# Regrouped semaphore allocation, a simpler weight-slab matmul helper, and retimed delta-rule steps among the projection quarters

A Trainium2 kernel in raw Bass, reviewed for correctness before it was run.

## The reference

~~~python
import math
import jax, jax.numpy as jnp
from jax import lax
import numpy as np
D_MODEL = 2048
BATCH = 1
SEQ = 256
DEPTH = 1
MIX_WIDTH = D_MODEL
DN_WIDTH = MIX_WIDTH // 2
DN_HEAD_DIM = 128
DN_HEADS = DN_WIDTH // DN_HEAD_DIM
POOL_WIDTH = MIX_WIDTH - DN_WIDTH
POOL_WINDOWS = (2, 4, 8, 16)
POOL_GROUPS = len(POOL_WINDOWS)
POOL_GROUP_DIM = POOL_WIDTH // POOL_GROUPS
SHORT_CONV = 4
CHUNK = 64
D_FF = 5632
FFN_CONV = 3
EPS = 1e-6
IN_WIDTH = 4 * DN_WIDTH + 2 * DN_HEADS + POOL_WIDTH
kernel_name = "hybrid_gdn_pool_convffn"
def rms_norm(x, w):
    xf = x.astype(jnp.float32)
    y = xf * lax.rsqrt(jnp.mean(xf * xf, axis=-1, keepdims=True) + EPS)
    return (y * w.astype(jnp.float32)).astype(x.dtype)
def l2norm(x):
    return x * lax.rsqrt(jnp.sum(x * x, axis=-1, keepdims=True) + EPS)
def causal_dwconv(x, w, b=None):
    K = w.shape[0]
    S = x.shape[1]
    xp = jnp.pad(x, ((0, 0), (K - 1, 0), (0, 0)))
    y = w[0] * xp[:, :S]
    for j in range(1, K):
        y = y + w[j] * xp[:, j:j + S]
    if b is not None:
        y = y + b
    return y
def chunk_gated_delta_rule(q, k, v, beta, g):
    B, H, S, dk = q.shape
    dv = v.shape[-1]
    n = S // CHUNK
    q = q * (dk ** -0.5)
    rs = lambda t: t.reshape(B, H, n, CHUNK, *t.shape[3:])
    q, k, v, beta, g = rs(q), rs(k), rs(v), rs(beta), rs(g)
    g = jnp.cumsum(g, axis=-1)
    k_beta = k * beta[..., None]
    v_beta = v * beta[..., None]
    idx = jnp.arange(CHUNK)
    causal = idx[:, None] >= idx[None, :]
    strict = idx[:, None] > idx[None, :]
    decay = jnp.exp(jnp.where(causal, g[..., :, None] - g[..., None, :], -jnp.inf))
    L = jnp.where(strict, jnp.einsum('bhncd,bhnmd->bhncm', k_beta, k) * decay, 0.0)
    eye = jnp.eye(CHUNK, dtype=q.dtype)
    rhs = jnp.concatenate([v_beta, k_beta * jnp.exp(g)[..., None]], axis=-1)
    sol = lax.linalg.triangular_solve(L + eye, rhs, left_side=True, lower=True, unit_diagonal=True)
    value, k_cum = sol[..., :dv], sol[..., dv:]
    qk = jnp.einsum('bhncd,bhnmd->bhncm', q, k) * decay
    q_g = q * jnp.exp(g)[..., None]
    k_tail = k * jnp.exp(g[..., -1:] - g)[..., None]
    g_last = jnp.exp(g[..., -1])
    xs = tuple(jnp.moveaxis(t, 2, 0) for t in (qk, q_g, k_tail, value, k_cum, g_last))
    def step(state, inp):
        qk_c, qg_c, kt_c, v_c, kc_c, gl_c = inp
        v_new = v_c - jnp.einsum('bhcd,bhde->bhce', kc_c, state)
        o = jnp.einsum('bhcd,bhde->bhce', qg_c, state) + jnp.einsum('bhcm,bhme->bhce', qk_c, v_new)
        state = state * gl_c[..., None, None] + jnp.einsum('bhcd,bhce->bhde', kt_c, v_new)
        return state, o
    state0 = jnp.zeros((B, H, dk, dv), dtype=q.dtype)
    _, o = lax.scan(step, state0, xs)
    return jnp.moveaxis(o, 0, 2).reshape(B, H, S, dv)
def multiscale_pool(u, pool_w, pool_scale):
    B, S, _ = u.shape
    uf = u.astype(jnp.float32).reshape(B, S, POOL_GROUPS, POOL_GROUP_DIM)
    csum = jnp.cumsum(uf, axis=1)
    pos = jnp.arange(1, S + 1, dtype=jnp.float32)[None, :, None]
    pooled = []
    for gi, w in enumerate(POOL_WINDOWS):
        c = csum[:, :, gi]
        prev = jnp.pad(c, ((0, 0), (w, 0), (0, 0)))[:, :S]
        pooled.append((c - prev) / jnp.minimum(pos, float(w)) - uf[:, :, gi])
    d = jnp.stack(pooled, axis=2)
    y = jnp.einsum('bsgc,gcd->bsgd', d, pool_w.astype(jnp.float32)).reshape(B, S, POOL_WIDTH)
    return (y * pool_scale.astype(jnp.float32)).astype(u.dtype)
def hybrid_layer(x, norm1_w, w_in, conv_qkv_w, a_log, dt_bias, out_norm_w, pool_w, pool_scale,
                 w_out, norm2_w, w_up, conv_ffn_w, conv_ffn_b, w_down):
    B, S, _ = x.shape
    f32 = jnp.float32
    h = rms_norm(x, norm1_w)
    proj = h @ w_in
    cuts = [3 * DN_WIDTH, 4 * DN_WIDTH, 4 * DN_WIDTH + DN_HEADS, 4 * DN_WIDTH + 2 * DN_HEADS]
    qkv, z, beta_logit, a_logit, u = jnp.split(proj, cuts, axis=-1)
    qkv = jax.nn.silu(causal_dwconv(qkv, conv_qkv_w))
    q, k, v = jnp.split(qkv, 3, axis=-1)
    to_heads = lambda t: t.reshape(B, S, DN_HEADS, DN_HEAD_DIM).transpose(0, 2, 1, 3).astype(f32)
    q = l2norm(to_heads(q))
    k = l2norm(to_heads(k))
    v = to_heads(v)
    beta = jax.nn.sigmoid(beta_logit.astype(f32)).transpose(0, 2, 1)
    g = (-jnp.exp(a_log.astype(f32)) *
         jax.nn.softplus(a_logit.astype(f32) + dt_bias.astype(f32))).transpose(0, 2, 1)
    o = chunk_gated_delta_rule(q, k, v, beta, g).transpose(0, 2, 1, 3)
    o = rms_norm(o, out_norm_w) * jax.nn.silu(z.reshape(B, S, DN_HEADS, DN_HEAD_DIM).astype(f32))
    o_dn = o.reshape(B, S, DN_WIDTH).astype(x.dtype)
    o_pool = multiscale_pool(u, pool_w, pool_scale)
    x = x + jnp.concatenate([o_dn, o_pool], axis=-1) @ w_out
    h = rms_norm(x, norm2_w)
    up = causal_dwconv(h @ w_up, conv_ffn_w, conv_ffn_b)
    gate, val = jnp.split(up, 2, axis=-1)
    x = x + (jax.nn.silu(gate) * val) @ w_down
    return x
def setup_inputs(seed: int = 0) -> dict:
    key = jax.random.key(seed)
    ks = jax.random.split(key, 17)
    nrm = lambda k, shape, s: jax.random.normal(k, shape, dtype=jnp.float32) * s
    L = DEPTH
    dt = jnp.exp(jax.random.uniform(ks[5], (L, DN_HEADS), minval=math.log(1e-3), maxval=math.log(0.1)))
    return {
        "x": nrm(ks[0], (BATCH, SEQ, D_MODEL), 1.0),
        "norm1_w": 1.0 + nrm(ks[1], (L, D_MODEL), 0.02),
        "w_in": nrm(ks[2], (L, D_MODEL, IN_WIDTH), D_MODEL ** -0.5),
        "conv_qkv_w": nrm(ks[3], (L, SHORT_CONV, 3 * DN_WIDTH), SHORT_CONV ** -0.5),
        "a_log": jnp.log(jax.random.uniform(ks[4], (L, DN_HEADS), minval=1.0, maxval=16.0)),
        "dt_bias": dt + jnp.log(-jnp.expm1(-dt)),
        "out_norm_w": 1.0 + nrm(ks[6], (L, DN_HEAD_DIM), 0.02),
        "pool_w": nrm(ks[7], (L, POOL_GROUPS, POOL_GROUP_DIM, POOL_GROUP_DIM), POOL_GROUP_DIM ** -0.5),
        "pool_scale": 1.0 + nrm(ks[8], (L, POOL_WIDTH), 0.02),
        "w_out": nrm(ks[9], (L, MIX_WIDTH, D_MODEL), MIX_WIDTH ** -0.5),
        "norm2_w": 1.0 + nrm(ks[10], (L, D_MODEL), 0.02),
        "w_up": nrm(ks[11], (L, D_MODEL, 2 * D_FF), D_MODEL ** -0.5),
        "conv_ffn_w": nrm(ks[12], (L, FFN_CONV, 2 * D_FF), FFN_CONV ** -0.5),
        "conv_ffn_b": nrm(ks[13], (L, 2 * D_FF), 0.01),
        "w_down": nrm(ks[14], (L, D_FF, D_MODEL), D_FF ** -0.5),
        "final_norm_w": 1.0 + nrm(ks[15], (D_MODEL,), 0.02),
    }
def reference(x, norm1_w, w_in, conv_qkv_w, a_log, dt_bias, out_norm_w, pool_w, pool_scale,
              w_out, norm2_w, w_up, conv_ffn_w, conv_ffn_b, w_down, final_norm_w):
    for l in range(DEPTH):
        x = hybrid_layer(x, norm1_w[l], w_in[l], conv_qkv_w[l], a_log[l], dt_bias[l], out_norm_w[l],
                         pool_w[l], pool_scale[l], w_out[l], norm2_w[l], w_up[l], conv_ffn_w[l],
                         conv_ffn_b[l], w_down[l])
    return rms_norm(x, final_norm_w)
_drawn_inputs = setup_inputs
def setup_inputs(seed=0):
    import zlib
    import numpy as np
    out = dict(_drawn_inputs(seed))
    spreads = {}
    factors = {'norm1_w': 3.317,
     'out_norm_w': 24.589,
     'pool_scale': 20.493,
     'norm2_w': 13.902,
     'conv_ffn_b': 27.463,
     'final_norm_w': 7.525}
    for name, (base, spread) in spreads.items():
        noise = np.random.default_rng([zlib.crc32(name.encode()), seed]).standard_normal(out[name].shape)
        drawn = base * np.exp(spread * noise) if base else spread * noise
        out[name] = __import__('jax').numpy.asarray(drawn.astype(out[name].dtype))
    for name, factor in factors.items():
        out[name] = (out[name] * factor).astype(out[name].dtype)
    return out
~~~

## The kernel before

This version passed the check below.

Parts that the change does not touch are left out, as marked.

~~~python
from contextlib import ExitStack
import concourse.bass as bass
from concourse import mybir
F32 = mybir.dt.float32
F32R = mybir.dt.float32r
ALU = mybir.AluOpType
ACT = mybir.ActivationFunctionType
P = 128
EPS = 1e-6
PAD = 3
LEVELS = (2, 4, 8, 16, 32)
WINDOWS = (2, 4, 8, 16)
C_NM = 0
C_CAUSAL = C_NM + 6 * P
C_EYE2 = C_CAUSAL + 64
C_TRI = C_EYE2 + 64
C_HALF = C_TRI + P
C_BLOCK = C_HALF + 64
C_COUNT = C_HALF + 2 * P
C_IDENT = C_COUNT + 64
C_ONES = C_IDENT + P
C_ALL = C_ONES + P
# ... lines 23 to 42 left out
def hybrid_layer(nc, x, norm1_w, w_in, conv_qkv_w, a_log, dt_bias, out_norm_w, pool_w, pool_scale,
                 w_out, norm2_w, w_up, conv_ffn_w, conv_ffn_b, w_down, final_norm_w, table, out):
    SEQ, D = x.shape[1], x.shape[2]
    HEADS = a_log.shape[1]
    DN = HEADS * P
    FF = w_down.shape[1]
    KD = D // P
    KF = FF // P
    TT = SEQ // P
    PAIRS, CHUNKS = HEADS // 2, SEQ // 64
    J = PAIRS * CHUNKS
    QSCALE = float(P) ** -0.5
    assert (SEQ, D, HEADS, FF) == (256, 2048, 8, 5632)
    OUT_B, UP_B, DOWN_B = 10, 14, 36
    DOWN_U, DOWN_T = 4 * DOWN_B, 4 * DOWN_B
    DOWN_STEPS = KF // 4
    PASSES = KD // 4
    IN_COLS = [512 * i for i in range(6)] + [4 * DN + 2 * HEADS + 512 * i for i in range(2)] \
# ... lines 61 to 65 left out
    with ctx:
        def sb(name, shape, dt=F32, where=ctx):
            return where.enter_context(nc.sbuf_tensor(name, shape, dt))
        def sem(name):
            return ctx.enter_context(nc.semaphore(name))
        ps = ctx.enter_context(nc.psum_tensor("ps", [P, 8, 512], F32))
# ... lines 72 to 93 left out
        vnew = sb("vnew", [P, PAIRS, 2, P], F32, phase_a)
        gates = sb("gates", [P, 16 * 14 + 16], F32, phase_a)
        sq_acc = sb("sq_acc", [P, 2], F32, phase_a)
        phase_a.close()
        fact = sb("fact", [P, KF, 512], F32R)
        gb = sb("gb", [P, 4, SEQ])
        xtok = scr[:, 0:2, :]
        h32 = scr[:, 0:2, :].rearrange("p a (t n) -> p (a t) n", n=SEQ)
        staged = scr[:, 2, 0:768].rearrange("p (i n) -> p i n", n=P)
        w_log = scr[:, 2, 1024:1280].rearrange("p (k n) -> p k n", n=16)
        lg = scr[0:16, 3, 0:256]
        lgd = scr[0:16, 3, 512:1024].rearrange("p (c d n) -> p c d n", c=CHUNKS, d=2)
        sqx = scr[:, 3, :]
        LT, Tm, TT_, X_ = (scr[:, i, :].rearrange("p (j n) -> p j n", n=P) for i in range(4))
        vb, kg, ktail = LT, Tm, X_
        sq_q, sq_k = scr[:, 3, :], scr[:, 2, :]
        diag_g = scr[:, 1, 0:1024].rearrange("p (j n) -> p j n", n=64)
        diag_b = scr[:, 1, 1024:2048].rearrange("p (j n) -> p j n", n=64)
        bdec = scr[:, 3, 0:1024].rearrange("p (j n) -> p j n", n=64)
        decay = dt_s[:, :].rearrange("p (j n) -> p j n", n=64)
        S = dt_s[:, :].rearrange("p (h n) -> p h n", n=P)
        diag_q, diag_eq = masked[:, 0:8].rearrange("p a n -> p (a n)").rearrange("p (j n) -> p j n", n=64), \
            masked[:, 8:16].rearrange("p a n -> p (a n)").rearrange("p (j n) -> p j n", n=64)
        win = masked[:, 0:8].rearrange("p a n -> p (a n)").rearrange("p (b k n) -> p b k n", b=2, k=2)
        qT, kT = qkv[:, 0], qkv[:, 1]
        by_problem = qkv[:, :, :, :].rearrange("p k h n -> p k (h n)").rearrange(
            "p k (j c h n) -> p (k j) c h n", j=PAIRS, c=CHUNKS, h=2)
        W = qkv[:, 1].rearrange("p h n -> p (h n)").rearrange("p (j h c) -> p j h c", j=J, h=2)
        oT = qkv[:, 2]
        pw = zT[:, :, :].rearrange("p h n -> p (h n)").rearrange("p (g k n) -> p g k n", g=4, k=2)
        rdiag = scr[:, 3, 1024:1280].rearrange("p (a n) -> p a n", n=P)
        sq_o = scr[:, 1, :].rearrange("p (c n) -> p c n", n=P)
        diag_o = scr[:, 3, :].rearrange("p (i n) -> p i n", n=P)
        def gcol(i, n=16):
            return gates[:, 16 * i:16 * i + n]
        g_in, g_beta, g_g = gates[:, 0:32], gcol(2), gcol(3)
        g_t1, g_t2, g_sum, g_eg, g_kt, g_nbeg = gcol(4), gcol(5), gcol(6, 64), gcol(10), gcol(11), gcol(12)
        g_cum, g_tot = g_sum[:, 0:16], g_sum[:, 16:32]
        g_last = g_sum[:, 32:64].rearrange("p (h j) -> p h j", h=2)
        al8, dt8 = gates[:, 208:216], gates[:, 216:224]
        g_t3 = gates[:, 224:240]
        g_norm = sumsq[:, 0:32]
        g_rq, g_rk, g_qs, g_brk, g_eq, g_ro = (sumsq[:, 16 * i:16 * i + 16] for i in range(6))
        N1, N2, NF, PSC, ONW, CB, CW, QW = 0, 16, 32, 48, 56, 57, 145, 409
        def col(n):
            return cols[:, n:n + 1]
        def over(ap, n):
            return ap.unsqueeze(2).to_broadcast([ap.shape[0], ap.shape[1], n])
        def times(ap, n):
            return ap.unsqueeze(1).to_broadcast([ap.shape[0], n, ap.shape[1]])
        def js(p):
            return slice(CHUNKS * p, CHUNKS * p + CHUNKS)
        def hs(p):
            return slice(2 * p, 2 * p + 2)
        def pbank(p, n):
            return ps[:, 4 + p, :].rearrange("p (c n) -> p c n", n=n)
        HALF = (slice(0, 64), slice(64, 128))
        raw_loaded = [sem("raw_loaded0"), sem("raw_loaded1")]
        hi_split, lo_split = sem("hi_split"), sem("lo_split")
        slabs = sem("slabs")
        copied = sem("copied")
        evacuated = sem("evacuated")
        tapped = sem("tapped")
        tap1, tap2 = sem("tap1"), sem("tap2")
        convolved = sem("convolved")
        silu_done = sem("silu_done")
        product = sem("product")
        product_hi, product_lo = sem("product_hi"), sem("product_lo")
        residual = sem("residual")
        squared, summed = sem("squared"), sem("summed")
        normed = sem("normed")
        act_hi, act_lo = sem("act_hi"), sem("act_lo")
        rstd_ready, sums_ready, root_ready = sem("rstd_ready"), sem("sums_ready"), sem("root_ready")
        x_loaded = [sem("x_loaded0"), sem("x_loaded1")]
        ident_loaded, ones_loaded, cst_loaded, norms_loaded, par_loaded, pool_w_loaded = (
            sem(n) for n in ("ident_loaded", "ones_loaded", "cst_loaded", "norms_loaded", "par_loaded", "pool_w_loaded"))
        x_turned, x_copied_act, x_copied_dve = sem("x_turned"), sem("x_copied_act"), sem("x_copied_dve")
        par_turned, cols_ready = sem("par_turned"), sem("cols_ready")
        x_squared, x_root, x_rstd, x_diag, rstd_rows = sem("x_squared"), sem("x_root"), sem("x_rstd"), sem("x_diag"), sem("rstd_rows")
        filled = sem("filled")
        zeroed = sem("zeroed")
        logits, logits_copied, logits_twice, logits_turned = sem("logits"), sem("logits_copied"), sem("logits_twice"), sem("logits_turned")
        gate_chain, minus_abs, gate_exp, gate_log, log_decay = sem("gate_chain"), sem("minus_abs"), sem("gate_exp"), sem("gate_log"), sem("log_decay")
        decay_sums, decay_summed, decay_exps, gates_ready = sem("decay_sums"), sem("decay_summed"), sem("decay_exps"), sem("gates_ready")
        diag_ready = sem("diag_ready")
        qk_turned, qk_sq, qk_root, qk_inv, norm_cols = (sem(n) for n in ("qk_turned", "qk_sq", "qk_root", "qk_inv", "norm_cols"))
        decay_rows, decay_diff, decay_bound, decay_exp, decay_ready, beta_decay, q_row, q_decay = (
            sem(n) for n in ("decay_rows", "decay_diff", "decay_bound", "decay_exp", "decay_ready", "beta_decay", "q_row", "q_decay"))
        kq, lt_ready, qkt_ready, qg_rows, qg_ready = (sem(n) for n in ("kq", "lt_ready", "qkt_ready", "qg_rows", "qg_ready"))
        tt_part, tt_first, t_turned, t_first = sem("tt_part"), sem("tt_first"), sem("t_turned"), sem("t_first")
        l_masked, lx, lx_copied, tlt, t_joined, t_back, tt_copied = (
            sem(n) for n in ("l_masked", "lx", "lx_copied", "tlt", "t_joined", "t_back", "tt_copied"))
        k_decayed = sem("k_decayed")
        k_tok, k_scaled, v_tok, v_scaled, w_prod, w_copied = (
            sem(n) for n in ("k_tok", "k_scaled", "v_tok", "v_scaled", "w_prod", "w_copied"))
        v_prod, v_copied, so_prod, s_ready, o_copied = (sem(n) for n in ("v_prod", "v_copied", "so_prod", "s_ready", "o_copied"))
        o_turned, o_sq, o_root, o_inv, o_diag, o_row, o_normed, o_gated, o_hi, o_lo = (
            sem(n) for n in ("o_turned", "o_sq", "o_root", "o_inv", "o_diag", "o_row", "o_normed", "o_gated", "o_hi", "o_lo"))
        pool_chain, pooled, pool_prod, pool_out, pool_hi, pool_lo = (
            sem(n) for n in ("pool_chain", "pooled", "pool_prod", "pool_out", "pool_hi", "pool_lo"))
        scaled = sem("scaled")
        y_weighted, y_turned, stored = sem("y_weighted"), sem("y_turned"), sem("stored")
        y_kept = [sem("y_kept_act"), sem("y_kept_dve")]
        y_scaled = [sem("y_scaled_act"), sem("y_scaled_dve")]
        def halves(t, slot, h):
            return t[:, slot, :].rearrange("p (k n) -> p k n", k=4)[:, :, 256 * h:256 * h + 256]
        SCHEDULE = {4: ("decay_rows", 0), 8: ("q_row", 0), 10: ("kq", 0), 12: ("qg_rows", 0), 13: ("first", 0)}
        for l in range(len(LEVELS)):
            SCHEDULE[15 + 3 * l], SCHEDULE[16 + 3 * l] = ("lx", l), ("join", l)
            if l < len(LEVELS) - 1:
                SCHEDULE[17 + 3 * l] = ("turn", l)
        SCHEDULE.update({32: ("k_tok", 0), 34: ("v_tok", 0), 36: ("w", 0)})
        for c, q in enumerate((38, 41, 44, 48)):
            SCHEDULE[q], SCHEDULE[q + 2] = ("values", c), ("outputs", c)
        SCHEDULE.update({52: ("mixer", 0), 54: ("o_sums", 0), 55: ("mix_split", 0), 58: ("o_rows", 0), 59: ("mix_split", 1)})
        QUARTERS = 64
        def pass_bank(d):
            return 4 if d % 2 == 0 else 0
        def y_piece(g, t):
            return xT[:, 4 * g + 2 * t:4 * g + 2 * t + 2, :].rearrange("p a n -> p (a n)")
        PIECES = [(0, 1, 1), (0, 0, 0), (1, 0, 1), (1, 1, 1), (2, 0, 0), (2, 1, 1), (3, 0, 0), (3, 1, 1)]
        block = ctx.enter_context(nc.Block())
        @block.sync
        def _(sp):
            for t in range(TT):
                sp.dma_start(xtok[:, t, :], x2[P * t:P * t + P, :]).then_inc(x_loaded[t], 16)
            for r, v, k in [(N1, norm1_w[0], 16), (N2, norm2_w[0], 16), (NF, final_norm_w, 16), (PSC, pool_scale[0], 8),
                            (ONW, out_norm_w[0], 1)]:
                sp.dma_start(staged[r:r + k, 0, :], v.rearrange("(t p) -> t p", p=P)).then_inc(norms_loaded, 16)
            def load(u, slot, src, first=False):
                if not first:
                    sp.wait_ge(lo_split, 2 * (u - 1))
                sp.dma_start(raw[:, slot, :].rearrange("p (k n) -> p k n", k=4),
                             src.rearrange("(k p) n -> p k n", p=P)).then_inc(raw_loaded[slot], 16)
            def load_block(b, w, c0, order=(0, 1, 2, 3)):
                for i, r in enumerate(order):
                    load(4 * b + i, i % 2, w[512 * r:512 * r + 512, bass.ds(c0, 512)])
            for i in range(2):
                load(i, i, w_in2[512 * i:512 * i + 512, 0:512], first=True)
            sp.dma_start(w_log, w_in2[:, 4 * DN:4 * DN + 2 * HEADS].rearrange("(k p) n -> p k n", p=P)).then_inc(par_loaded, 16)
            sp.dma_start(staged[0:88, 1, :], conv_ffn_b[0].rearrange("(t p) -> t p", p=P)).then_inc(par_loaded, 16)
            for t in range(3):
                sp.dma_start(staged[0:88, 2 + t, :], conv_ffn_w[0, t, :].rearrange("(t p) -> t p", p=P)).then_inc(par_loaded, 16)
            sp.dma_start(staged[0:96, 5, :], conv_qkv_w[0].rearrange("j (t p) -> (j t) p", p=P)).then_inc(par_loaded, 16)
            sp.dma_start(al8, a_log[0:1, :].to_broadcast([P, 8])).then_inc(par_loaded, 16)
            sp.dma_start(dt8, dt_bias[0:1, :].to_broadcast([P, 8])).then_inc(par_loaded, 16)
            sp.dma_start(cst[:, :], table[:, 0:C_IDENT]).then_inc(cst_loaded, 16)
            sp.dma_start(pw, pool_w[0].rearrange("g (k p) n -> p g k n", p=P)).then_inc(pool_w_loaded, 16)
            for i in range(2, 4):
                load(i, i % 2, w_in2[512 * i:512 * i + 512, 0:512])
# ... lines 244 to 259 left out
            for g, t, e in PIECES:
                done[e] += 1
                sp.wait_ge(y_scaled[e], done[e])
                sp.dma_start(out2[P * t:P * t + P, 512 * g:512 * g + 512], y_piece(g, t)).then_inc(stored, 16)
            sp.wait_ge(stored, 16 * 8)
        @block.gpsimd
        def _(pool):
            pool.memset(eps[:, :], EPS)
            pool.memset(vnew[:, :, :, :], 0.0)
            pool.memset(ub[:, :, 0:PAD], 0.0).then_inc(filled, 1)
            pool.wait_ge(cst_loaded, 16)
            pool.wait_ge(logits, 1)
            pool.wait_ge(act_hi, 4)
            pool.wait_ge(act_lo, 4)
            pool.memset(LT, 0.0).then_inc(zeroed, 1)
            pool.wait_ge(decay_summed, 1)
            pool.tensor_tensor(diag_g, times(cst[:, C_EYE2:C_EYE2 + 64], J), over(g_cum, 64), ALU.mult).then_inc(diag_ready, 1)
            pool.wait_ge(norm_cols, 1)
            pool.tensor_tensor(diag_b, times(cst[:, C_EYE2:C_EYE2 + 64], J), over(g_brk, 64), ALU.mult).then_inc(diag_ready, 1)
            pool.tensor_tensor(qkt[:, :, :], times(cst[:, C_CAUSAL:C_CAUSAL + 64], J), over(g_rk, 64), ALU.mult).then_inc(diag_ready, 1)
            pool.wait_ge(norm_cols, 2)
            pool.tensor_tensor(diag_q, times(cst[:, C_EYE2:C_EYE2 + 64], J), over(g_qs, 64), ALU.mult).then_inc(diag_ready, 1)
            pool.wait_ge(norm_cols, 3)
            pool.tensor_tensor(diag_eq, times(cst[:, C_EYE2:C_EYE2 + 64], J), over(g_eq, 64), ALU.mult).then_inc(diag_ready, 1)
            pool.wait_ge(qg_rows, PAIRS)
            for l in range(len(LEVELS)):
                for p in range(PAIRS):
                    if l == 0:
                        pool.wait_ge(lt_ready, p + 1)
                    else:
                        pool.wait_ge(lx, PAIRS * (l - 1) + p + 1)
                    pool.tensor_tensor(masked[:, js(p), :], LT[:, js(p), :], times(cst[:, C_NM + P * l:C_NM + P * l + P], CHUNKS),
                                       ALU.mult).then_inc(l_masked, 1)
            n = 0
            pool.wait_ge(lx, PAIRS * len(LEVELS))
            for g, w in enumerate(WINDOWS):
                u = uT[:, 2 * g:2 * g + 2, :]
                pool.wait_ge(evacuated, 24 + 2 * g + 2)
                src, b, s = u, 0, 1
                while s < w:
                    dst = win[:, b]
                    pool.tensor_tensor(dst[:, :, s:], src[:, :, s:], src[:, :, :SEQ - s], ALU.add)
                    pool.tensor_copy(dst[:, :, 0:s], src[:, :, 0:s]).then_inc(pool_chain, 1)
                    n += 1
                    pool.wait_ge(pool_chain, n)
                    src, b, s = dst, 1 - b, 2 * s
                mean = win[:, b]
                pool.tensor_tensor(mean[:, :, 0:16], src[:, :, 0:16],
                                   times(cst[:, C_COUNT + 16 * g:C_COUNT + 16 * g + 16], 2), ALU.mult)
                pool.tensor_scalar(mean[:, :, 16:], src[:, :, 16:], 1.0 / w, None, ALU.mult).then_inc(pool_chain, 1)
                n += 1
                pool.wait_ge(pool_chain, n)
                pool.tensor_tensor(u, mean, u, ALU.subtract).then_inc(pooled, 1)
                pool.wait_ge(pooled, g + 1)
            pool.wait_ge(rstd_ready, 1)
            with pool.Fori(0, DOWN_B - UP_B) as i:
# ... lines 316 to 319 left out
        def _(a):
            def copy(o, i):
                return a.activation(o, i, ACT.Copy)
            a.dma_start(ident[:, :], table[:, C_IDENT:C_IDENT + P]).then_inc(ident_loaded, 16)
            a.dma_start(ones[:, :], table[:, C_ONES:C_ONES + P]).then_inc(ones_loaded, 16)
            a.wait_ge(filled, 1)
# ... lines 326 to 617 left out
        def _(v):
# ... lines 619 to 890 left out
            lo(10, 3)
            def dve_out_block(b, i, first=False):
                lo(b, 0)
                post_add(4 * b - 4, (silu_done, 29) if first else (residual, 4 * i - 7))
# ... lines 895 to 926 left out
            v.reciprocal(rstd[:, :], rstd[:, :]).then_inc(rstd_ready, 1)
            def dve_up_block(b, i, prev, first=False):
                lo(b, 0)
                if prev is not None:
# ... lines 931 to 959 left out
            def post_weight(g):
                for t in range(4 * g, 4 * g + 4):
                    v.wait_ge(squared, 16 + t + 1)
                    v.tensor_scalar(xT[:, t, :], xT[:, t, :], cols[:, NF + t:NF + t + 1], None, ALU.mult).then_inc(y_weighted, 1)
            for d in range(PASSES):
                t = 4 * (d - 1)
# ... lines 966 to 982 left out
                    lo_down(d, 4, i)
                if d == 0:
                    product_split_lo(10)
                lo_down(d, 9)
                lo_down(d, 10)
                if d:
                    v.wait_ge(y_turned, 2 * d)
                    v.tensor_copy(y_piece(d - 1, 1), ps[:, pass_bank(d - 1) + 1, :]).then_inc(y_kept[1], 1)
            for f in range(4):
                post_add(DOWN_T + 12, (residual, 16 + 9), bank=pass_bank(3), tiles=(f,))
                post_residual(12, 28, DOWN_T + 12, tiles=(f,))
                post_sum(28, tiles=(f,))
            post_weight(3)
            v.wait_ge(root_ready, 2)
            v.reciprocal(y_rstd[:, :], y_rstd[:, :]).then_inc(rstd_ready, 1)
            v.wait_ge(rstd_ready, 2)
            for g, t, e in PIECES:
                if e == 1:
                    v.wait_ge(y_kept[t] if g < 3 else y_turned, g + 1 if g < 3 else 8)
                    v.tensor_scalar(y_piece(g, t), y_piece(g, t) if g < 3 else ps[:, pass_bank(3) + t, :], y_rstd[:, t:t + 1], None,
                                    ALU.mult).then_inc(y_scaled[1], 1)
        @block.tensor
        def _(t_e):
            t = t_e
            def slab(slot, f, k, x, start, stop, bank):
                n_cols = 2048 // k
                wh = w_hi[:, slot, :].rearrange("p (k n) -> p k n", k=k)
                wl = w_lo[:, slot, :].rearrange("p (k n) -> p k n", k=k)
                for n in range(k):
                    c = slice(P * f, P * f + P)
                    t.matmul(ps[:, bank, :], wh[:, n, c], x[n], start=start and n == 0, stop=False)
                    last = t.matmul(ps[:, bank, 0:SEQ], wl[:, n, c], x[n][:, 0:SEQ], start=False, stop=stop and n == k - 1)
                return last
            def quarter(b, i, f):
                if f % 2 == 0:
                    t.wait_ge(lo_split, 8 * b + 2 * i + f // 2 + 1)
                if i == 0 and not (isinstance(b, int) and b == 0):
                    t.wait_ge(evacuated, 4 * b + f - 3)
                slab(i % 2, f, 4, [act[:, 4 * i + n, :] for n in range(4)], i == 0, i == 3, f).then_inc(slabs, 1)
            def unit(b, i):
                for f in range(4):
                    quarter(b, i, f)
            t.wait_ge(ident_loaded, 16)
            for n in range(TT):
                t.wait_ge(x_loaded[n], 16)
                for i in (6, 7, 0, 1, 2, 3, 4, 5) if n else range(8):
                    for k in range(2):
                        last = t.transpose(ps[:, i, SEQ * k + P * n:SEQ * k + P * n + P], xtok[:, n, P * (2 * i + k):P * (2 * i + k) + P],
                                           ident[:, :])
                    if n:
                        last.then_inc(x_turned, 1)
            t.wait_ge(norms_loaded, 16 * 5)
            t.wait_ge(x_copied_dve, 2)
            t.transpose(ps[:, 6, 0:57], staged[0:57, 0, :], ident[0:57, 0:57]).then_inc(par_turned, 1)
            t.wait_ge(ones_loaded, 16)
            for n in range(TT):
                t.wait_ge(x_diag, n + 1)
                last = t.matmul(ps[:, 7, P * n:P * n + P], ones[:, :], rdiag[:, n, :], start=True, stop=True)
            last.then_inc(rstd_rows, 1)
            t.wait_ge(x_copied_dve, 3)
            t.wait_ge(x_copied_act, 3)
            for i in range(4):
                t.wait_ge(act_lo, i + 1)
                unit(0, i)
                if i == 2:
                    t.wait_ge(par_loaded, 16 * 8)
                    at = CB
                    for tile, rows in ((1, 88), (2, 88), (3, 88), (4, 88), (5, 96)):
# ... lines 1051 to 1053 left out
            t.wait_ge(normed, KD)
            t.wait_ge(x_copied_act, 5)
            for k in range(KD):
                last = t.matmul(ps[0:16, 4, 0:SEQ], w_log[:, k, :], h32[:, k, :], start=k == 0, stop=k == KD - 1)
            last.then_inc(logits, 1)
            unit(1, 0)
            t.wait_ge(logits_twice, 1)
            for c in range(CHUNKS):
                last = t.matmul(ps[:, 5, 16 * c:16 * c + 16], lgd[:, c].rearrange("p d n -> p (d n)"), ident[0:16, 0:16],
                                start=True, stop=True)
            last.then_inc(logits_turned, 1)
            for i in range(1, 4):
                unit(1, i)
# ... lines 1067 to 1069 left out
            def turn_tokens(k):
                t.wait_ge(silu_done, 8 * k + 8)
                for p in range(PAIRS):
                    if k:
                        t.wait_ge(qk_sq, CHUNKS * p + CHUNKS)
                    for c in range(CHUNKS):
                        last = t.transpose(ps[:, 4 + p, P * c:P * c + P],
                                           by_problem[:, PAIRS * k + p, c].rearrange("p h n -> p (h n)"), ident[:, :])
                    last.then_inc(qk_turned, 1)
            for i in range(4):
                unit(4, i)
                if i == 1:
                    turn_tokens(0)
            t.wait_ge(qk_sq, J)
            t.wait_ge(log_decay, 1)
            t.wait_ge(cst_loaded, 16)
            t.matmul(ps[:, 5, 64:80], cst[:, C_TRI:C_TRI + P], g_g, start=True, stop=True)
            t.matmul(ps[:, 5, 80:96], cst[:, C_BLOCK:C_BLOCK + P], g_g, start=True, stop=True)
            for h in range(2):
                last = t.matmul(ps[:, 5, 96 + 16 * h:112 + 16 * h], cst[:, C_HALF + P * h:C_HALF + P * h + P], g_g, start=True, stop=True)
            last.then_inc(decay_sums, 1)
            for i in range(4):
                unit(5, i)
                if i == 1:
                    t.wait_ge(decay_summed, 1)
                    turn_tokens(1)
            def broadcast(out, lhsT, diag, p):
                return t.matmul(out, lhsT, diag[:, js(p), :].rearrange("p j n -> p (j n)"), start=True, stop=True)
            def pe_step(step, k):
                for p in range(PAIRS):
                    bank = 4 + p
                    n = PAIRS * k + p
                    if step == "decay_rows":
                        t.wait_ge(diag_ready, 2)
                        t.wait_ge(gates_ready, 1)
                        broadcast(ps[:, bank, 0:SEQ], cst[:, C_BLOCK:C_BLOCK + P], diag_g, p)
                        broadcast(ps[:, bank, SEQ:], cst[:, C_BLOCK:C_BLOCK + P], diag_b, p).then_inc(decay_rows, 1)
                    elif step == "q_row":
                        t.wait_ge(diag_ready, 4)
                        t.wait_ge(beta_decay, p + 1)
                        broadcast(ps[:, bank, 0:SEQ], cst[:, C_BLOCK:C_BLOCK + P], diag_q, p).then_inc(q_row, 1)
                    elif step == "kq":
                        t.wait_ge(silu_done, 16)
                        t.wait_ge(q_decay, p + 1)
                        for c in range(CHUNKS):
                            for h in range(2):
                                last = t.matmul(ps[HALF[h], bank, P * c:P * c + P].rearrange("p (a n) -> p a n", a=2),
                                                by_problem[:, PAIRS + p, c, h, :], by_problem[:, p:PAIRS + p + 1:PAIRS, c, h, :],
                                                start=True, stop=True)
                        last.then_inc(kq, 1)
                    elif step == "qg_rows":
                        t.wait_ge(diag_ready, 5)
                        t.wait_ge(qkt_ready, p + 1)
                        for h in range(2):
                            last = broadcast(ps[:, bank, SEQ * h:SEQ * h + SEQ], cst[:, C_HALF + P * h:C_HALF + P * h + P], diag_eq, p)
                        last.then_inc(qg_rows, 1)
                    elif step == "first":
                        t.wait_ge(tt_first, p + 1)
                        t.wait_ge(qg_ready, p + 1)
                        for c in range(CHUNKS):
                            last = t.transpose(ps[:, bank, P * c:P * c + P], TT_[:, CHUNKS * p + c, :], ident[:, :])
                        last.then_inc(t_turned, 1)
                    elif step in ("lx", "join", "turn"):
                        if step == "lx":
                            t.wait_ge(l_masked, n + 1)
                            t.wait_ge(tt_copied if k else t_first, n - PAIRS + 1 if k else p + 1)
                        elif step == "join":
                            t.wait_ge(lx_copied, n + 1)
                        else:
                            t.wait_ge(t_joined, n + 1)
                        for c in range(CHUNKS):
                            j = CHUNKS * p + c
# ... lines 1142 to 1148 left out
                            else:
                                last = t.matmul(o, X_[:, j, :], TT_[:, j, :], start=True, stop=True)
                        last.then_inc({"lx": lx, "join": tlt, "turn": t_back}[step], 1)
                    elif step in ("k_tok", "v_tok"):
                        if step == "k_tok":
                            t.wait_ge(t_joined, PAIRS * (len(LEVELS) - 1) + p + 1)
                        else:
                            t.wait_ge(k_decayed, p + 1)
                            t.wait_ge(silu_done, 24)
                        for c in range(CHUNKS):
                            tokens = by_problem[:, (PAIRS if step == "k_tok" else 2 * PAIRS) + p, c]
                            last = t.transpose(ps[:, bank, P * c:P * c + P], tokens.rearrange("p h n -> p (h n)"), ident[:, :])
                        last.then_inc(k_tok if step == "k_tok" else v_tok, 1)
                    elif step == "w":
                        t.wait_ge(v_scaled, p + 1)
                        for c in range(CHUNKS):
                            last = t.matmul(ps[:, bank, P * c:P * c + P], kg[:, CHUNKS * p + c, :], TT_[:, CHUNKS * p + c, :],
                                            start=True, stop=True)
                        last.then_inc(w_prod, 1)
                    elif step == "values":
                        j = CHUNKS * p + k
                        t.wait_ge(o_copied if k else w_copied, n - PAIRS + 1 if k else p + 1)
                        last = t.matmul(ps[:, bank, 0:P], TT_[:, j, :], vb[:, j, :], start=True, stop=k == 0)
                        if k:
                            t.wait_ge(s_ready, n - PAIRS + 1)
                            for h in range(2):
                                last = t.matmul(ps[HALF[h], bank, 0:P], W[:, j, h, :], S[:, 2 * p + h, :], start=False, stop=True)
                        last.then_inc(v_prod, 1)
                    elif step == "outputs":
                        j = CHUNKS * p + k
                        t.wait_ge(v_copied, n + 1)
                        for h in range(2):
                            o = ps[:, bank, P + 64 * h:P + 64 * h + 64]
# ... lines 1182 to 1184 left out
                        if k < CHUNKS - 1:
                            last = t.matmul(ps[:, bank, 256:512], ktail[:, j, :], vnew[:, p, :, :].rearrange("p h n -> p (h n)"),
                                            start=True, stop=True)
                        last.then_inc(so_prod, 1)
                    elif step == "mixer":
                        t.wait_ge(pooled, p + 1)
                        t.wait_ge(pool_w_loaded, 16)
                        t.wait_ge(o_copied, PAIRS * (CHUNKS - 1) + p + 1)
                        for f in range(2):
                            for c in range(2):
                                last = t.matmul(ps[:, bank, SEQ * f:SEQ * f + SEQ], pw[:, p, c, P * f:P * f + P], uT[:, 2 * p + c, :],
                                                start=c == 0, stop=c == 1)
                        last.then_inc(pool_prod, 1)
                    elif step == "o_sums":
                        t.wait_ge(pool_out, 2 * p + 2)
                        for c in range(4):
                            last = t.transpose(ps[:, bank, P * c:P * c + P], oT[:, 2 * p + c // TT, P * (c % TT):P * (c % TT) + P],
                                               ident[:, :])
                        last.then_inc(o_turned, 1)
                    elif step == "o_rows":
                        t.wait_ge(o_diag, p + 1)
                        t.matmul(ps[:, bank, :], ones[:, :], diag_o[:, 4 * p:4 * p + 4, :].rearrange("p i n -> p (i n)"),
                                 start=True, stop=True).then_inc(o_row, 1)
            for q in range(QUARTERS):
                if q in SCHEDULE:
                    pe_step(*SCHEDULE[q])
                quarter(6 + q // 16, q // 4 % 4, q % 4)
            for i, (ready, n) in enumerate(((pool_lo, 1), (pool_lo, 2), (o_lo, 2), (o_lo, 4))):
                t.wait_ge(ready, n)
                unit(OUT_B, i)
            with t.Fori(OUT_B + 1, OUT_B + 4) as b:
                for i in range(4):
                    unit(b, i)
            for i in range(4):
                t.wait_ge(act_lo, 4 + i + 1)
                unit(UP_B, i)
                if i == 2:
                    t.wait_ge(summed, KD)
                    t.wait_ge(o_normed, PAIRS)
                    t.matmul(ps[:, 4, 0:SEQ], ones[:, :], sumsq[:, :], start=True, stop=True).then_inc(sums_ready, 1)
            with t.Fori(UP_B + 1, UP_B + 22) as b:
                for i in range(4):
                    unit(b, i)
            def down_unit(d, n, i=0):
                u = DOWN_U + DOWN_STEPS * d + n
                for f in range(4):
                    if f % 2 == 0:
                        t.wait_ge(lo_split, 2 * u + f // 2 + 1 + 4 * i)
                    if n == 0 and d:
                        t.wait_ge(evacuated, DOWN_T + 4 * (d - 2) + f + 1)
                    x = [fact[:, bass.ds(8 * i + 4 * n + k, 1), :].rearrange("p a n -> p (a n)") for k in range(4)]
                    slab(u % 2, f, 4, x, n == 0, n == DOWN_STEPS - 1, pass_bank(d) + f).then_inc(slabs, 1)
            def turn(g):
                t.wait_ge(y_weighted, 4 * g + 4)
                for n in range(TT):
                    for k in range(4):
                        last = t.transpose(ps[:, pass_bank(g) + n, P * k:P * k + P], xT[:, 4 * g + k, P * n:P * n + P], ident[:, :])
                    last.then_inc(y_turned, 1)
            t.wait_ge(root_ready, 1)
            t.wait_ge(product_lo, KF - 4)
            for d in range(PASSES):
                if d >= 2:
                    t.wait_ge(y_kept[0], d - 1)
                    t.wait_ge(y_kept[1], d - 1)
                for n in range(3):
                    down_unit(d, n)
                with t.Fori(0, 3) as i:
                    down_unit(d, 3, i)
                    down_unit(d, 4, i)
                if d:
                    turn(d - 1)
                down_unit(d, 9)
                if d == 0:
                    t.wait_ge(product_lo, KF)
                down_unit(d, 10)
            t.wait_ge(summed, 2 * KD)
# ... lines 1261 to 1264 left out
_INS = ["x", "norm1_w", "w_in", "conv_qkv_w", "a_log", "dt_bias", "out_norm_w", "pool_w", "pool_scale",
        "w_out", "norm2_w", "w_up", "conv_ffn_w", "conv_ffn_b", "w_down", "final_norm_w"]
def kernel(**inputs):
# ... lines 1268 to 1275 left out
    for name, a in arrays.items():
        args.append(nc.dram_tensor(name, a.shape, mybir.dt.from_np(a.dtype), kind="ExternalInput").ap())
    shape = arrays["in_x"].shape
    args.append(nc.dram_tensor("out_y", shape, F32, kind="ExternalOutput").ap())
# ... lines 1280 to 1283 left out
~~~

## The change

The version tidies the kernel. Semaphores are allocated in small related groups, the aliases `qT` and `kT` are dropped, and `slab` loses its `k` parameter because every caller uses four row tiles. The delta-rule steps from `q_row` to the last level join move one quarter later in `SCHEDULE`. This gives the vector, scalar and pool engines one more projection quarter to finish the decay work before the tensor engine needs it. The arithmetic is meant to stay the same.

~~~diff
--- before.py
+++ after.py
@@ -114,9 +114,8 @@
         S = dt_s[:, :].rearrange("p (h n) -> p h n", n=P)
         diag_q, diag_eq = masked[:, 0:8].rearrange("p a n -> p (a n)").rearrange("p (j n) -> p j n", n=64), \
             masked[:, 8:16].rearrange("p a n -> p (a n)").rearrange("p (j n) -> p j n", n=64)
         win = masked[:, 0:8].rearrange("p a n -> p (a n)").rearrange("p (b k n) -> p b k n", b=2, k=2)
-        qT, kT = qkv[:, 0], qkv[:, 1]
         by_problem = qkv[:, :, :, :].rearrange("p k h n -> p k (h n)").rearrange(
             "p k (j c h n) -> p (k j) c h n", j=PAIRS, c=CHUNKS, h=2)
         W = qkv[:, 1].rearrange("p h n -> p (h n)").rearrange("p (j h c) -> p j h c", j=J, h=2)
         oT = qkv[:, 2]
@@ -164,45 +163,71 @@
         normed = sem("normed")
         act_hi, act_lo = sem("act_hi"), sem("act_lo")
         rstd_ready, sums_ready, root_ready = sem("rstd_ready"), sem("sums_ready"), sem("root_ready")
         x_loaded = [sem("x_loaded0"), sem("x_loaded1")]
-        ident_loaded, ones_loaded, cst_loaded, norms_loaded, par_loaded, pool_w_loaded = (
-            sem(n) for n in ("ident_loaded", "ones_loaded", "cst_loaded", "norms_loaded", "par_loaded", "pool_w_loaded"))
-        x_turned, x_copied_act, x_copied_dve = sem("x_turned"), sem("x_copied_act"), sem("x_copied_dve")
+        ident_loaded, ones_loaded, cst_loaded = sem("ident_loaded"), sem("ones_loaded"), sem("cst_loaded")
+        norms_loaded = sem("norms_loaded")
+        par_loaded = sem("par_loaded")
+        pool_w_loaded = sem("pool_w_loaded")
+        x_turned = sem("x_turned")
+        x_copied_act, x_copied_dve = sem("x_copied_act"), sem("x_copied_dve")
         par_turned, cols_ready = sem("par_turned"), sem("cols_ready")
-        x_squared, x_root, x_rstd, x_diag, rstd_rows = sem("x_squared"), sem("x_root"), sem("x_rstd"), sem("x_diag"), sem("rstd_rows")
+        x_squared, x_root = sem("x_squared"), sem("x_root")
+        x_rstd, x_diag = sem("x_rstd"), sem("x_diag")
+        rstd_rows = sem("rstd_rows")
         filled = sem("filled")
         zeroed = sem("zeroed")
-        logits, logits_copied, logits_twice, logits_turned = sem("logits"), sem("logits_copied"), sem("logits_twice"), sem("logits_turned")
-        gate_chain, minus_abs, gate_exp, gate_log, log_decay = sem("gate_chain"), sem("minus_abs"), sem("gate_exp"), sem("gate_log"), sem("log_decay")
-        decay_sums, decay_summed, decay_exps, gates_ready = sem("decay_sums"), sem("decay_summed"), sem("decay_exps"), sem("gates_ready")
+        logits, logits_turned = sem("logits"), sem("logits_turned")
+        logits_copied, logits_twice = sem("logits_copied"), sem("logits_twice")
+        gate_chain = sem("gate_chain")
+        minus_abs = sem("minus_abs")
+        gate_exp, gate_log = sem("gate_exp"), sem("gate_log")
+        log_decay = sem("log_decay")
+        decay_sums, decay_summed = sem("decay_sums"), sem("decay_summed")
+        decay_exps = sem("decay_exps")
         diag_ready = sem("diag_ready")
-        qk_turned, qk_sq, qk_root, qk_inv, norm_cols = (sem(n) for n in ("qk_turned", "qk_sq", "qk_root", "qk_inv", "norm_cols"))
-        decay_rows, decay_diff, decay_bound, decay_exp, decay_ready, beta_decay, q_row, q_decay = (
-            sem(n) for n in ("decay_rows", "decay_diff", "decay_bound", "decay_exp", "decay_ready", "beta_decay", "q_row", "q_decay"))
-        kq, lt_ready, qkt_ready, qg_rows, qg_ready = (sem(n) for n in ("kq", "lt_ready", "qkt_ready", "qg_rows", "qg_ready"))
-        tt_part, tt_first, t_turned, t_first = sem("tt_part"), sem("tt_first"), sem("t_turned"), sem("t_first")
-        l_masked, lx, lx_copied, tlt, t_joined, t_back, tt_copied = (
-            sem(n) for n in ("l_masked", "lx", "lx_copied", "tlt", "t_joined", "t_back", "tt_copied"))
+        qk_turned = sem("qk_turned")
+        qk_sq, qk_root = sem("qk_sq"), sem("qk_root")
+        qk_inv, norm_cols = sem("qk_inv"), sem("norm_cols")
+        gates_ready = sem("gates_ready")
+        decay_rows, q_row, qg_rows = sem("decay_rows"), sem("q_row"), sem("qg_rows")
+        decay_diff, decay_bound = sem("decay_diff"), sem("decay_bound")
+        decay_exp = sem("decay_exp")
+        decay_ready, beta_decay, q_decay = sem("decay_ready"), sem("beta_decay"), sem("q_decay")
+        kq = sem("kq")
+        lt_ready, qkt_ready, qg_ready = sem("lt_ready"), sem("qkt_ready"), sem("qg_ready")
+        tt_part, tt_first = sem("tt_part"), sem("tt_first")
+        t_turned, t_first = sem("t_turned"), sem("t_first")
+        l_masked = sem("l_masked")
+        lx, lx_copied = sem("lx"), sem("lx_copied")
+        tlt, t_joined = sem("tlt"), sem("t_joined")
+        t_back, tt_copied = sem("t_back"), sem("tt_copied")
+        k_tok, v_tok = sem("k_tok"), sem("v_tok")
+        k_scaled, v_scaled = sem("k_scaled"), sem("v_scaled")
         k_decayed = sem("k_decayed")
-        k_tok, k_scaled, v_tok, v_scaled, w_prod, w_copied = (
-            sem(n) for n in ("k_tok", "k_scaled", "v_tok", "v_scaled", "w_prod", "w_copied"))
-        v_prod, v_copied, so_prod, s_ready, o_copied = (sem(n) for n in ("v_prod", "v_copied", "so_prod", "s_ready", "o_copied"))
-        o_turned, o_sq, o_root, o_inv, o_diag, o_row, o_normed, o_gated, o_hi, o_lo = (
-            sem(n) for n in ("o_turned", "o_sq", "o_root", "o_inv", "o_diag", "o_row", "o_normed", "o_gated", "o_hi", "o_lo"))
-        pool_chain, pooled, pool_prod, pool_out, pool_hi, pool_lo = (
-            sem(n) for n in ("pool_chain", "pooled", "pool_prod", "pool_out", "pool_hi", "pool_lo"))
+        w_prod, w_copied = sem("w_prod"), sem("w_copied")
+        v_prod, v_copied = sem("v_prod"), sem("v_copied")
+        so_prod, s_ready, o_copied = sem("so_prod"), sem("s_ready"), sem("o_copied")
+        o_turned, o_sq, o_root = sem("o_turned"), sem("o_sq"), sem("o_root")
+        o_inv, o_diag, o_row = sem("o_inv"), sem("o_diag"), sem("o_row")
+        o_normed, o_gated = sem("o_normed"), sem("o_gated")
+        o_hi, o_lo = sem("o_hi"), sem("o_lo")
+        pool_chain, pooled = sem("pool_chain"), sem("pooled")
+        pool_prod, pool_out = sem("pool_prod"), sem("pool_out")
+        pool_hi, pool_lo = sem("pool_hi"), sem("pool_lo")
         scaled = sem("scaled")
-        y_weighted, y_turned, stored = sem("y_weighted"), sem("y_turned"), sem("stored")
+        y_weighted = sem("y_weighted")
+        y_turned = sem("y_turned")
         y_kept = [sem("y_kept_act"), sem("y_kept_dve")]
         y_scaled = [sem("y_scaled_act"), sem("y_scaled_dve")]
+        stored = sem("stored")
         def halves(t, slot, h):
             return t[:, slot, :].rearrange("p (k n) -> p k n", k=4)[:, :, 256 * h:256 * h + 256]
-        SCHEDULE = {4: ("decay_rows", 0), 8: ("q_row", 0), 10: ("kq", 0), 12: ("qg_rows", 0), 13: ("first", 0)}
+        SCHEDULE = {4: ("decay_rows", 0), 9: ("q_row", 0), 11: ("kq", 0), 13: ("qg_rows", 0), 14: ("first", 0)}
         for l in range(len(LEVELS)):
-            SCHEDULE[15 + 3 * l], SCHEDULE[16 + 3 * l] = ("lx", l), ("join", l)
+            SCHEDULE[16 + 3 * l], SCHEDULE[17 + 3 * l] = ("lx", l), ("join", l)
             if l < len(LEVELS) - 1:
-                SCHEDULE[17 + 3 * l] = ("turn", l)
+                SCHEDULE[18 + 3 * l] = ("turn", l)
         SCHEDULE.update({32: ("k_tok", 0), 34: ("v_tok", 0), 36: ("w", 0)})
         for c, q in enumerate((38, 41, 44, 48)):
             SCHEDULE[q], SCHEDULE[q + 2] = ("values", c), ("outputs", c)
         SCHEDULE.update({52: ("mixer", 0), 54: ("o_sums", 0), 55: ("mix_split", 0), 58: ("o_rows", 0), 59: ("mix_split", 1)})
@@ -1003,23 +1028,20 @@
                                     ALU.mult).then_inc(y_scaled[1], 1)
         @block.tensor
         def _(t_e):
             t = t_e
-            def slab(slot, f, k, x, start, stop, bank):
-                n_cols = 2048 // k
-                wh = w_hi[:, slot, :].rearrange("p (k n) -> p k n", k=k)
-                wl = w_lo[:, slot, :].rearrange("p (k n) -> p k n", k=k)
-                for n in range(k):
-                    c = slice(P * f, P * f + P)
-                    t.matmul(ps[:, bank, :], wh[:, n, c], x[n], start=start and n == 0, stop=False)
-                    last = t.matmul(ps[:, bank, 0:SEQ], wl[:, n, c], x[n][:, 0:SEQ], start=False, stop=stop and n == k - 1)
+            def slab(slot, f, x, start, stop, bank):
+                wh, wl = (w[:, slot, :].rearrange("p (k n) -> p k n", k=4)[:, :, P * f:P * f + P] for w in (w_hi, w_lo))
+                for n in range(4):
+                    t.matmul(ps[:, bank, :], wh[:, n, :], x[n], start=start and n == 0, stop=False)
+                    last = t.matmul(ps[:, bank, 0:SEQ], wl[:, n, :], x[n][:, 0:SEQ], start=False, stop=stop and n == 3)
                 return last
             def quarter(b, i, f):
                 if f % 2 == 0:
                     t.wait_ge(lo_split, 8 * b + 2 * i + f // 2 + 1)
                 if i == 0 and not (isinstance(b, int) and b == 0):
                     t.wait_ge(evacuated, 4 * b + f - 3)
-                slab(i % 2, f, 4, [act[:, 4 * i + n, :] for n in range(4)], i == 0, i == 3, f).then_inc(slabs, 1)
+                slab(i % 2, f, [act[:, 4 * i + n, :] for n in range(4)], i == 0, i == 3, f).then_inc(slabs, 1)
             def unit(b, i):
                 for f in range(4):
                     quarter(b, i, f)
             t.wait_ge(ident_loaded, 16)
@@ -1232,9 +1254,9 @@
                         t.wait_ge(lo_split, 2 * u + f // 2 + 1 + 4 * i)
                     if n == 0 and d:
                         t.wait_ge(evacuated, DOWN_T + 4 * (d - 2) + f + 1)
                     x = [fact[:, bass.ds(8 * i + 4 * n + k, 1), :].rearrange("p a n -> p (a n)") for k in range(4)]
-                    slab(u % 2, f, 4, x, n == 0, n == DOWN_STEPS - 1, pass_bank(d) + f).then_inc(slabs, 1)
+                    slab(u % 2, f, x, n == 0, n == DOWN_STEPS - 1, pass_bank(d) + f).then_inc(slabs, 1)
             def turn(g):
                 t.wait_ge(y_weighted, 4 * g + 4)
                 for n in range(TT):
                     for k in range(4):
~~~

## The check

The check is the build for the chip, then a run in the instruction-level simulator with its race detector on. The run must end, and the outputs must be finite and agree with the reference within bounds. The ways it can end:

A. it passes
B. a data race: two accesses to the same memory (SBUF, PSUM or DRAM) that nothing orders, a PSUM bank conflict among them
C. a semaphore race: a wait that different increments can meet, or an increment or clear that is not ordered with a wait and can change what the wait sees
D. deadlock or hang: instructions wait on each other for ever, whether the build finds the cycle, the simulator stops, or the run times out
E. NaN or inf turns up in an output or on the way
F. wrong values: finite, but they differ from the reference by more than the check allows
G. a read of memory that was never written or still holds another tile's data, or an access out of bounds
H. the build refuses the kernel: no space, an operand or instruction that the hardware rules do not allow, or a check of the builder such as low-precision accumulation
I. the chip stops the program with an error

## The review, before the run

**Schedule keys.** The old keys were 4, 8, 10, 12, 13, then lx at 15, 18, 21, 24, 27, join at 16..28 and turn at 17..26. The new keys are 4, 9, 11, 13, 14, then lx at 16, 19, 22, 25, 28, join at 17, 20, 23, 26, 29 and turn at 18, 21, 24, 27. Keys 16 to 29 are each used once and 14 is free for `first`. The next key, `k_tok` at 32, is untouched. No entry overwrites another, and the dependency order of the steps is unchanged.

**PSUM banks 4 to 7.** Each step writes bank `4 + p` after an explicit wait on the last reader:
- `q_row` waits `beta_decay`, `kq` waits `q_decay`, and `qg_rows` waits `qkt_ready`.
- `first` waits `tt_first` and `qg_ready`.
- lx waits `t_first` or `tt_copied`, join waits `lx_copied`, and turn waits `t_joined`.
- `k_tok` waits `t_joined` at `PAIRS * (len(LEVELS) - 1) + p + 1`.

None of these counts comes from the quarter number. The projection quarters write only banks 0 to 3.

**Scratch reuse.** Pool overwrites `masked`, which holds `diag_q` and `diag_eq`, only after `pool.wait_ge(qg_rows, PAIRS)`. It reuses `masked` as `win` only after `pool.wait_ge(lx, PAIRS * len(LEVELS))`. Both waits follow the steps wherever they sit.

**Deadlock at the block boundary.** This is the place that deserves the least trust, because most of the scalar and vector streams are not shown. `SCHEDULE` contains `mix_split`, which `pe_step` does not handle. That suggests the other engines read the same dictionary and move with it.

At q=16 the tensor engine runs lx for level 0, then `quarter(7, 0, 0)`. That quarter waits `lo_split` ≥ 57 and `evacuated` ≥ 25.
- If a consumer does the lx copy first, the lx products are already issued before the quarter.
- If it evacuates first, block 6 needs only quarters up to 15, which precede the step.

Neither order closes a cycle. Join at 17 needs lx copies that were produced from position 16. The old version already ran join, turn, lx and join across positions 16 to 19, so these step kinds have met the boundary before. The early steps move within units of block 6, where lo halves are needed only at even `f`. A fixed quarter number hidden in another stream would break this argument, but nothing shown suggests one.

**Weight slots.** `load` still waits `lo_split` at `2 * (u - 1)`. One `slabs` increment per quarter is kept, so the counts used to reuse `w_hi` and `w_lo` are unchanged.

**`slab`.** Both visible callers passed 4. The view `rearrange(...)[:, :, P * f:P * f + P]` followed by `[:, n, :]` selects the same 128 columns as the old `wh[:, n, c]`. `stop and n == 3` equals the old `n == k - 1`. The start flag, the 512-column hi product and the 256-column lo product are the same. The hi matmul of `n == 0` still opens each accumulation group, over the whole bank. The generator unpacks exactly two views.

**Semaphores.** The old and new names were compared one by one. Every name is still bound to a semaphore of the same name, including `gates_ready`, `k_decayed`, `diag_ready`, `qg_rows` and `stored`. The total is unchanged, so space on the chip is not affected. No increment or wait is edited, and each semaphore that the moved steps raise is raised by one engine alone, so no new pair of increments can satisfy one wait.

**Removed aliases.** A remaining use of `qT` or `kT` in an omitted line would stop the build with a name error. The visible readers use `by_problem`, `W` and `oT`. The data lies in (pair, chunk, head) order, so the plain views `qkv[:, 0]` and `qkv[:, 1]` would not index a head correctly. They look like leftovers.

**Numerics and uninitialised reads.** No operand, dtype or initial write changes. Only the issue time of the steps moves.

Chances: A 0.87, B 0.03, C 0.01, D 0.05, E 0.005, F 0.01, G 0.005, H 0.015, I 0.005.

Forecast: A

## The result

The version passed the check.

## Which parts matter

Each of these was run through the same check:

- the change without its part at lines 168 to 204 (from `ident_loaded, ones_loaded, cst_loaded, norms_loaded, par_loaded, pool_`) of the kernel before: passed the check

## Why

Two runs decide. The whole change passed, and so did the change without its part at lines 168 to 204. That part holds both the regrouped semaphores and the shifted `SCHEDULE` entries. The second run therefore shows the new `slab` and the removed `qT`, `kT` passing alone, and the first adds the other two edits. Neither of those two was run without the other.

**Schedule keys.** With five levels the new keys are 16, 19, 22, 25, 28 for lx, 17 to 29 in threes for join, and 18, 21, 24, 27 for turn. The earlier steps sit at 4, 9, 11, 13 and 14. All are distinct, all are below `k_tok` at 32, and the order of the steps is the old one.

The dictionary drops a colliding entry silently. Had lx and join moved while turn stayed at `17 + 3 * l`, each turn but none of the lx steps would have replaced its join. Levels 0 to 3 would then have lost their join. Turn waits `t.wait_ge(t_joined, n + 1)`, so a hang would be likely (not run). Moving the level steps by four quarters would have put the last join on 32, where `SCHEDULE.update({32: ("k_tok", 0), ...})` replaces it.

**Banks 4 to 7.** The quarter number does not order these accesses; semaphores do. Examples are `t.wait_ge(q_decay, p + 1)` before kq, `t.wait_ge(qkt_ready, p + 1)` before qg_rows and `t.wait_ge(lx_copied, n + 1)` before join. The counts use `p` or `n = PAIRS * k + p`, where `k` is the level or chunk, so a later position leaves them unchanged. The projection quarters write banks 0 to 3, because `quarter` passes `f` as the bank.

**Pool scratch.** `masked` first holds `diag_q` and `diag_eq`. Pool overwrites it only after `pool.wait_ge(qg_rows, PAIRS)`, and uses it as `win` only after `pool.wait_ge(lx, PAIRS * len(LEVELS))`. Both waits follow the step, wherever it sits.

**Block boundary.** lx of level 0 now stands in front of `quarter(7, 0, 0)`, which waits for `evacuated` at 25 and `lo_split` at 57. In code order the tensor engine issues the step first and waits afterwards, so a consumer that wants lx before it evacuates block 6 is served once the waits inside lx are met. A stream still bound to the old position could have broken this: it might hold back an evacuation that an intervening quarter needs. The pass shows that no such wait closes a cycle. Most of the scalar stream and much of the vector stream are left out, so the text does not show how they place their work.

**`slab`.** With four row tiles the view has 512 columns, and `P * f:P * f + P` ends at 512 for `f` = 3. The columns match the old `c`. The flag `start=start and n == 0` is kept. The Trainium skill's page "PSUM — Partial Sum Buffer" says a starting matmul clears the bank's written bits and overwrites. Without `n == 0`, the second, third and fourth high products of the first slab would each have started again in mid-group, which on the chip discards the earlier sum (not run).

**Names.** Each semaphore keeps its name and the total is unchanged. A forgotten one that some line still uses would have stopped the build with a name error, as would a remaining use of `qT` or `kT`.

The evidence does not settle whether the later positions save time, or how much slack each step now has.

## On a chip

The simulator pass does not show the numerical margin on a chip: the Trainium skill's page "ScalarE: Activation LUTs" gives measured errors of up to 165 units in the last place for `exp`, and whether the simulator reproduces them is not shown. Whether the retimed steps remove stalls is also open, and nothing shown measures it.

## The review in hindsight

The forecast was right. The deciding step was to expand both key lists and then look for each step's order in its waits: "None of these counts comes from the quarter number." Together with the column and flag comparison in `slab` and the name-by-name check of the semaphores, this closed every visible edit except the removed aliases `qT` and `kT`.

One step was looser than its wording. "Neither order closes a cycle" considers a single consumer at q=16 that either copies lx or evacuates first. Two engines may share that work, and the other moved steps meet quarters with waits of their own. Adding that "these step kinds have met the boundary before" argues from similarity, since the moved positions differ from the old ones. The review did name this as the least trusted place and said what would break it, and the run supports it.

## What to carry to other kernels

When steps move in a position-keyed schedule, expand the keys to numbers and look for collisions, because a dictionary loses an overwritten step without any message. Then check that each step's buffers are guarded by its own waits and counts, and that no wait between the old and the new position depends on the moved step. When a matmul helper is simplified, compare the operand columns and the condition on the start flag, since a start in mid-group discards the partial sum.
